# A change to a kernel

A Trainium2 kernel in raw Bass. Each change is traced through the code before it is run; then its result is given, and at the end why.

## The inputs

From the reference program:

~~~python
D_MODEL = 1024
BATCH = 1
SEQ = 512
DEPTH = 1
CHUNK = 64
HEAD_DIM = 64
CONV_GROUPS = 8
CONV_DIM = CONV_GROUPS * HEAD_DIM
RWKV_HEADS = 8
RWKV_DIM = RWKV_HEADS * HEAD_DIM
MIX_DIM = CONV_DIM + RWKV_DIM
CONV_K = 3
DECAY_RANK = 64
ICLR_RANK = 64
GATE_RANK = 160
D_FF = 2816
RWKV_COLS = 3 * RWKV_DIM + DECAY_RANK + ICLR_RANK + GATE_RANK
IN_COLS = 3 * CONV_DIM + RWKV_COLS
RMS_EPS = 1e-6
GN_EPS = HEAD_DIM * 1e-5
DEPTH_2 = 2
Q_BLOCK = 128
EPS = 1e-6
GLA_HEADS = 4
GLA_DK = 64
GLA_DV = 128
GLA_RANK = 16
GLA_TAU = 16.0
DSA_HEADS = 4
DSA_HD = 128
IDX_HEADS = 8
IDX_HD = 64
TOPK_MAX = 256
DIFF_HEADS = 4
DIFF_HD = 64
BR_W = 512
N_BRANCH = 3
N_IN = int(sum(SIZES))
SPLIT_AT = [int(s) for s in np.cumsum(SIZES)[:-1]]
F32 = jnp.float32
_drawn_inputs = setup_inputs
def setup_inputs(seed=0):
    out = dict(first_inputs(seed))
    for name, value in second_inputs(seed + 1).items():
        if name != "x":
            out[name + "_2"] = value
    return out
def setup_inputs(seed=0):
    import zlib
    import numpy as np
    out = dict(_drawn_inputs(seed))
    spreads = {}
    factors = {'w2': 2.688,
     'a0': 2.822,
     'k_k': 5.236,
     'k_a': 4.63,
     'lnx_w': 5.042,
     'lnx_b': 7.663,
     'post_mix_g': 2.888,
     'pre_ffn_g': 2.881,
     'ffn_conv_b': 4.502,
     'post_ffn_g': 4.039,
     'norm_g_2': 3.809,
     'gla_ba_2': 3.949,
     'gla_norm_g_2': 8.0,
     'dsa_qn_g_2': 8.0,
     'dsa_kn_g_2': 8.0,
     'diff_qn_g_2': 8.0,
     'diff_kn_g_2': 8.0,
     'diff_lq1_2': 4.373,
     'diff_lk1_2': 8.0,
     'diff_lq2_2': 3.369,
     'diff_lk2_2': 8.0}
    for name, (base, spread) in spreads.items():
        noise = np.random.default_rng([zlib.crc32(name.encode()), seed]).standard_normal(out[name].shape)
        drawn = base * np.exp(spread * noise) if base else spread * noise
        out[name] = __import__('jax').numpy.asarray(drawn.astype(out[name].dtype))
    for name, factor in factors.items():
        out[name] = (out[name] * factor).astype(out[name].dtype)
    return out
~~~

## The kernel

This version passes the check below. Parts that the changes do not touch are left out, as marked.

~~~python
import concourse.bass as bass
from concourse import mybir
F32 = mybir.dt.float32
F32R = mybir.dt.float32r
ALU = mybir.AluOpType
ACT = mybir.ActivationFunctionType
AX_X = mybir.AxisListType.X
P = 128
T = 512
D = 1024
TT = T // P
KT = D // P
# ... lines 13 to 16 left out
BR = 512
JT = BR // P
GN_EPS = 64 * 1e-5
DECAY = 0.6065306597126334
RS = 32
# ... lines 22 to 28 stand in the diff
    at, out = 0, {}
    for name, n in sizes:
        out[name] = at
        at += n
    return out, at
# ... lines 34 to 39 left out
class Panel:
    def __init__(self, name, pieces, kt, tokens, k0):
# ... lines 42 to 45 left out
        self.tokens = tokens
        self.w = sum(c[2] for c in pieces)
SHARED = ("seam", "w raw", "w hi half", "w hi", "w lo half", "w lo part", "w lo", "w used")
class Steps:
    def __init__(self, known=None):
        self.known = known
        self.found = {}
        self.moved = {}
class Engine:
    def __init__(self, steps, name, eng, sems):
        self.steps, self.name, self.eng, self.sems = steps, name, eng, sems
        self.done = sems.get(name)
        self.n, self.covered, self.stage = 0, {}, None
    def key(self, step):
        return step if self.stage is None or step[0] in SHARED else (self.stage, step)
    def counted(self, step):
        self.n += 1
        step = self.key(step)
        assert step not in self.steps.found, step
        self.steps.found[step] = (self.name, self.n)
    def alias(self, step, same):
        self.steps.found[self.key(step)] = self.steps.found[self.key(same)]
    def moved(self, step, name, dmas):
        self.steps.moved[name] = self.steps.moved.get(name, 0) + 16 * dmas
        step = self.key(step)
        assert step not in self.steps.found, step
        self.steps.found[step] = (name, self.steps.moved[name])
    def at(self, step):
        known = self.steps.known
        return known.found[self.key(step)][1] if known else 0
    def before(self, stage, step):
        known = self.steps.known
        return known.found[step if stage is None else (stage, step)][1] if known else 0
    def point(self, step):
        known = self.steps.known
        return self.sems[known.found[self.key(step)][0] if known else "pe"], self.at(step)
    def so_far(self):
        return self.n if self.steps.known else 0
    def wait_ge(self, sem, value):
        if self.covered.get(sem.name, 0) < value:
            self.covered[sem.name] = value
            self.eng.wait_ge(sem, value)
def lay_out(nc, A):
# ... lines 89 to 92 left out
        at = [start]
# ... lines 94 to 102 left out
    take, at = area(BASE)
# ... lines 104 to 126 left out
    take, at = area(m.arena)
# ... lines 128 to 135 left out
    m.APR = take("a_r", [P, 2, JT, T])
# ... lines 137 to 139 left out
    m.Vt = take("v_tokens", [P, TT, BR])
# ... lines 141 to 143 left out
    m.yT = take("y_feats", [P, JT, T])
# ... lines 145 to 150 left out
    m.S = take("state", [P, 2, JT, CK])
    m.stmp = take("state_tmp", [P, JT, CK])
# ... lines 153 to 157 left out
    take, at = area(shared)
# ... lines 159 to 182 left out
    take, at = area(m.low_at)
# ... lines 184 to 188 left out
    take, at = area(shared)
    bt_at = at[0]
    m.BT = [take("b_tokens0", [P, JT, P])]
    m.KT = take("k_tokens", [P, JT, P])
# ... lines 193 to 198 left out
    m.BT.append(place("b_tokens1", [P, JT, P], F32, inv_at + 8 * JT * CK))
    m.rhs = place("chunk_rhs", [P, JT, CK], F32, step_at)
    take, at = area(m.low_at)
    rb_at = at[0]
    m.RB = [take("scores_r_b0", [P, 2 * JT, CK]), place("scores_r_b1", [P, 2 * JT, CK], F32, inv_at)]
    ak_at = at[0]
    m.AK = take("scores_a_k", [P, 2 * JT, CK])
    m.Ti.append(place("inverse_step1", [P, 2, 2, JT, CK // 2], F32, at[0]))
    m.RK = take("scores_r_k", [P, 2 * JT, CK])
# ... lines 208 to 212 left out
    m.sa = place("chunk_sa", [P, BR], F32, ab_at)
    assert at[0] <= m.low_at + 4 * (JT * T + BR + T)
    take, at = area(m.APR_at)
# ... lines 216 to 226 left out
    take, at = area(m.arena)
# ... lines 228 to 233 left out
    take, at = area(m.arena)
# ... lines 235 to 252 left out
    step(q.affine_select(out=m.ident[:, :], in_=m.ident[:, :], compare_op=ALU.not_equal, fill=1.0, base=0,
                         pattern=[[-1, P]], channel_multiplier=1), "ident")
# ... lines 255 to 271 left out
        step(q.affine_select(out=m.smask_w[:, i, :], in_=m.smask_w[:, i, :], compare_op=ALU.is_ge if i else ALU.is_gt,
                        fill=0.0, base=0, pattern=[[1, P]], channel_multiplier=-1), ("table 15", i))
# ... lines 274 to 280 left out
        step(q.affine_select(out=v, in_=v, compare_op=ALU.is_ge, fill=0.0, base=-b,
                               pattern=[[-2 * b, P // (2 * b)], [0, b]], channel_multiplier=1), ("table 17", b))
    for v, b in lower:
        step(q.affine_select(out=v, in_=v, compare_op=ALU.is_ge, fill=0.0, base=2 * b - 1,
                               pattern=[[2 * b, P // (2 * b)], [0, b]], channel_multiplier=-1), ("table 18", b))
# ... lines 286 to 293 left out
def split_hi(act, m, g, n):
# ... lines 295 to 298 left out
    act.eng.activation(m.wh[:, g % 2, 0:n], m.raw[:, g % 2, 0:n], ACT.Copy).then_inc(act.done, 1)
    act.counted(("w hi", g))
def split_hi_halves(act, m, g, n):
# ... lines 302 to 304 left out
    for half in range(2):
        c = slice(n // 2 * half, n // 2 * (half + 1))
        act.wait_ge(act.done, act.so_far())
        act.eng.activation(m.wh[:, g % 2, c], m.raw[:, g % 2, c], ACT.Copy).then_inc(act.done, 1)
        act.counted(("w hi", g) if half else ("w hi half", g))
def split_hi_half(act, m, g, n, half):
# ... lines 311 to 314 left out
    act.eng.activation(m.wh[:, g % 2, c], m.raw[:, g % 2, c], ACT.Copy).then_inc(act.done, 1)
# ... lines 316 to 324 left out
def split_lo_part(eng, m, g, n, part, parts):
    c = slice(n // parts * part, n // parts * (part + 1))
    eng.wait_ge(eng.done, eng.so_far())
    eng.wait_ge(eng.sems["act"], eng.at(("w hi half", g) if 2 * part < parts else ("w hi", g)))
# ... lines 329 to 337 left out
def spare_hi(act, first, g, i):
# ... lines 339 to 341 left out
    act.eng.activation(hi[:, :], raw[:, :], ACT.Copy).then_inc(act.done, 1)
# ... lines 343 to 352 left out
    def key(self, step, *t):
        return ("seam", self.name, step) + t
# ... lines 355 to 376 left out
def seam_hi(act, m, seam, t):
    for q in range(2):
        act.wait_ge(act.done, act.so_far())
        act.wait_ge(act.sems["pe"], act.at(seam.key("turn", t, q)))
        act.eng.activation(m.hH[:, 4 * q:4 * q + 4, P * t:P * t + P],
                           m.PS[:, seam.bank(t, q), :].rearrange("p (a b) -> p a b", a=4), ACT.Copy).then_inc(act.done, 1)
        act.counted(seam.key("hi", t, q))
def seam_lo(dve, m, seam, t):
    for q in range(2):
        h = slice(4 * q, 4 * q + 4), slice(P * t, P * t + P)
# ... lines 387 to 433 left out
def quarter_sums(pe, m, out, kind, x, begin, end):
    for j in range(4):
        q = slice(RS * j, RS * j + RS)
        last = pe.eng.matmul(out[q, :], m.ind[:, kind, q], x[:, j, :], start=begin, stop=end, skip_group_check=True)
    return last
def quarter_spread(pe, m, kind, outs):
    for r in (m.rnH, m.rnL):
        for step, j, out in outs:
            q = slice(RS * j, RS * j + RS)
# ... lines 443 to 459 left out
class Banks:
    def __init__(self, pe):
        self.pe, self.reader = pe, {}
    def use(self, bank, reader):
        if bank in self.reader:
            owner, value = self.reader[bank]
            self.pe.wait_ge(self.pe.sems[owner], value)
        known = self.pe.steps.known
        self.reader[bank] = known.found[self.pe.key(reader)] if known else ("pe", 0)
def turn(pe, m, banks, step, bank, reader, blocks, rows=P, at=0):
    banks.use(bank, reader)
    m.bank[pe.key(step)] = bank
    for i, b in enumerate(blocks):
        n = b.shape[1]
        last = pe.eng.transpose(m.PS[0:n, bank, rows * i:rows * i + rows], b, m.ident[at:at + rows, at:at + rows])
    last.then_inc(pe.done, 1)
    pe.counted(step)
def project(pe, m, w, x, out, kt=KT, ks=None, opens=True):
    for k in range(kt) if ks is None else ks:
        for i, (a, b) in enumerate(((w[0], x[0]), (w[0], x[1]), (w[1], x[0]))):
            last = pe.eng.matmul(out, a(k), b(k), start=(opens and k == 0 and i == 0), stop=(k == kt - 1 and i == 2),
                                 skip_group_check=ks is not None)
    return last
def mixer(m, A, done, sems, seam):
    pe_done, act_done, dve_done, pool_done = (done[n] for n in ("pe", "act", "dve", "pool"))
    PS = m.PS
# ... lines 486 to 506 left out
    for p0, mu, dst in ((2, "mu_k", m.BK[:, 1]), (4, "mu_r", m.APR[:, 1]), (6, "mu_v", m.vq[:, :])):
# ... lines 508 to 511 left out
    def tok(s):
        return slice(CK * s, CK * s + CK)
# ... lines 514 to 527 left out
    def sync(E):
# ... lines 529 to 532 left out
        for p in range(NP):
# ... lines 534 to 549 left out
                        w_loaded[g % 2], 16)
            E.moved(("w raw", g), f"w_loaded{g % 2}", 2)
            if p == NP - 1:
                E.wait_ge(pe_done, E.at(("score 23 mm", TT - 1)))
                E.wait_ge(pe_done, E.at(("score 1 mm", TT - 1)))
# ... lines 555 to 561 stand in the diff
                                     up[:, :, DFF * h + P * i:DFF * h + P * i + P]).then_inc(up_loaded[i], 16)
                    E.moved(("w raw", NP + i), f"up_loaded{i}", 2)
                E.wait_ge(dve_done, E.at(("mix", TT - 1)))
                for t in range(TT):
                    sp.dma_start(m.x[:, t, :], A["x"][0, P * t:P * t + P, :]).then_inc(x_loaded[t], 16)
# ... lines 567 to 573 left out
    def tensor(E, banks):
        pe = E.eng
        aux = [0]
        def aux_bank(reader):
            b = 4 + aux[0] % 4
            aux[0] += 1
            banks.use(b, reader)
            return b
        def turned(step, reader, blocks, rows=P):
            b = 4 + aux[0] % 4
            aux[0] += 1
            turn(E, m, banks, step, b, reader, blocks, rows)
        def one(step, reader, lhsT, rhs):
            b = aux_bank(reader)
# ... lines 588 to 590 left out
        def panel(p, only=None):
            E.wait_ge(*E.point(("w lo", p)))
            H, L = view(m.wh, p), view(m.wl, p)
            for i in range((panels[p][2] + P - 1) // P):
# ... lines 595 to 597 left out
                b, c = 2 * (p % 2) + i, slice(P * i, P * i + n)
                banks.use(b, ("evac", p, i))
# ... lines 600 to 616 left out
        for j in range(4):
            banks.use(4 + j, ("n1", "lo", j))
# ... lines 619 to 630 left out
        c0 = slice(0, P), slice(P, 2 * P)
        for i in range(2):
            banks.use(i, ("evac", 0, i))
        banks.use(2, ("evac", 1, 0))
        E.wait_ge(act_done, E.at(("w hi half", FIRST)))
        for k in range(KT):
# ... lines 637 to 639 left out
            for i in range(2):
                pe.matmul(PS[:, i, :], H0[:, k, c0[i]], m.hH[:, k, :], start=k == 0, stop=False, skip_group_check=True)
            E.wait_ge(dve_done, E.at(("n1", "lo", k)))
            for i in range(2):
                pe.matmul(PS[:, i, :], H0[:, k, c0[i]], m.hL[:, k, :], start=False, stop=False, skip_group_check=True)
# ... lines 645 to 648 left out
        for k in range(KT):
            for x in (m.hH, m.hL):
                pe.matmul(PS[0:32, 2, :], H1[:, k, :], x[:, k, :], start=k == 0 and x is m.hH, stop=False,
                          skip_group_check=True)
        E.wait_ge(dve_done, E.at(("w lo", FIRST)))
        for i in range(2):
            for k in range(KT):
                last = pe.matmul(PS[:, i, :], L0[:, k, c0[i]], m.hH[:, k, :], start=False, stop=k == KT - 1,
                                 skip_group_check=True)
# ... lines 658 to 661 left out
        for k in range(KT):
            last = pe.matmul(PS[0:32, 2, :], L1[:, k, :], m.hH[:, k, :], start=False, stop=k == KT - 1,
                             skip_group_check=True)
# ... lines 665 to 677 left out
        panel(3, only=1)
        panel(4, only=0)
# ... lines 680 to 683 left out
        panel(4, only=1)
        panel(5, only=0)
# ... lines 686 to 692 left out
        panel(5, only=1)
# ... lines 694 to 698 left out
        panel(CONV, only=0)
# ... lines 700 to 702 left out
        panel(CONV, only=1)
        def turn_v(c):
            E.wait_ge(dve_done, E.at(("q", NZ - 1)))
            turn(E, m, banks, ("turn v", c), (1, 1, 4, 5)[c], ("v tokens", c), [m.vq[:, j, P * c:P * c + P] for j in range(JT)])
        def y_mean(t, b):
            E.wait_ge(dve_done, E.at(("y", 2 * t + 1)))
            banks.use(b, ("y centred", t))
            m.bank[E.key(("y mean", t))] = b
            pe.matmul(PS[:, b, :], m.bd[:, :], m.yT[:, :, P * t:P * t + P], start=True, stop=True).then_inc(pe_done, 1)
            E.counted(("y mean", t))
        def y_sums(t, b):
            E.wait_ge(act_done, E.at(("y sq", t)))
            banks.use(b, ("y var", t))
# ... lines 716 to 718 left out
        def y_spread(t, b):
            E.wait_ge(dve_done, E.at(("y rstd", t)))
            E.wait_ge(act_done, E.at(("spread rows", JT - 1)))
            banks.use(b, ("y scaled", t))
# ... lines 723 to 729 left out
        def fill(slot):
            steps = fill_steps[slot]
            what, t = Y_AT.get(slot, (None, 0))
            if what == "spread":
                y_spread(t, 1 - bank(*steps[0][0:2]))
            for p, i, k in steps:
                if k == 0:
                    E.wait_ge(*E.point(("w lo", p)))
                    banks.use(bank(p, i), ("evac", p, i))
                c = slice(P * i, P * i + P)
# ... lines 740 to 747 left out
            if what == "mean":
                y_mean(t, 1 - bank(*steps[-1][0:2]))
            if what == "sums":
                y_sums(t, 1 - bank(*steps[-1][0:2]))
        def out_part(q, t, ks):
            p, tt, k0 = NPROJ + q, slice(P * t, P * t + P), JT * (q // 2)
# ... lines 754 to 757 left out
        def out_mm(q, t):
            E.wait_ge(dve_done, E.at(("mix lo", q // 2, t)))
            if q < 2:
                banks.use(2 * t + q, seam.key("post out", t))
# ... lines 762 to 771 left out
        four = [(0, 0), (1, 1), (0, 1), (1, 0)]
        def half(x, l):
            return first_half(x, l)[:, 0, :, :]
        def scores_ab(c, b):
            for e in range(2):
                banks.use(b + e, ("AB", c))
            for j in range(JT):
                for d, e in four:
                    tt = tok(2 * c + d)
                    pe.matmul(PS[tok(d), b + e, CK * j:CK * j + CK], m.BK[tok(e), 0, j, tt], m.APR[tok(e), 0, j, tt],
                              start=True, stop=True)
            for j in range(JT):
                for d, e in four:
                    at = CK * (2 * c + d)
                    last = pe.matmul(PS[tok(d), b + e, 256 + CK // 2 * j:256 + CK // 2 * (j + 1)],
                                     m.APR[tok(e), 0, j, at:at + CK], m.BK[tok(e), 0, j, at:at + CK:2],
# ... lines 788 to 790 left out
        def scores_1(c, b):
            for e in range(2):
                banks.use(b + e, ("RB", c))
            for j in range(JT):
                for d, e in four:
                    tt = tok(2 * c + d)
                    last = pe.matmul(PS[tok(d), b + e, CK * j:CK * j + CK], m.BK[tok(e), 0, j, tt],
                                     m.APR[tok(e), 1, j, tt], start=True, stop=True)
            last.then_inc(pe_done, 1)
            E.counted(("score 1 mm", c))
        def scores_23(c, b):
            for e in range(2):
                banks.use(b + e, ("RK", c))
            for j in range(JT):
                for d, e in four:
                    tt = tok(2 * c + d)
                    last = pe.matmul(PS[tok(d), b + e, P * j:P * j + P], m.BK[tok(e), 1, j, tt],
                                     m.APR[tok(e), :, j, tt], start=True, stop=True)
            last.then_inc(pe_done, 1)
            E.counted(("score 23 mm", c))
        def turn_bk(c, q, b):
            turn(E, m, banks, ("turn bk", c, q), b, ("bk tokens", c, q),
                 [m.BK[:, q, j, P * c:P * c + P] for j in range(JT)])
        def turn_x(c, l):
            b = 6 + c % 2
            banks.use(b, ("XT", c, l))
# ... lines 817 to 822 left out
        def level(u, l, b):
# ... lines 824 to 827 left out
            for d in range(2):
                banks.use(b + d, ("T", u, l))
            for i in range(2 * JT):
                for d, e in four:
                    o = PS[tok(e), b + d, CK // 2 * i:CK // 2 * (i + 1)].rearrange("p (n i) -> p n i", i=1 << l)
                    last = pe.matmul(o, m.AB[2 * u + i // JT][tok(d), JT * e + i % JT, :],
                                     half(m.X[u][tok(d), i, e:e + 1, :], l), start=True, stop=True)
            last.then_inc(pe_done, 1)
            E.counted(("NX", u, l))
        def update(u, l, b):
            E.wait_ge(dve_done, E.at(("T", u, l)))
            for e in range(2):
                banks.use(b + e, ("X", u, l))
            for i in range(2 * JT):
                c, j = 2 * u + i // JT, i % JT
                if j == 0:
                    E.wait_ge(act_done, E.at(("XT", c, l)))
                for d, e in four:
                    last = pe.matmul(PS[tok(d), b + e, CK // 2 * i:CK // 2 * (i + 1)], m.XT[c][tok(e), 2 * j + d, :],
# ... lines 847 to 946 stand in the diff
            scores_ab(c, 2 + 2 * c)
        turn_v(0)
        fill(("i", 0))
        scores_ab(3, 2)
# ... lines 951 to 966 left out
            if c == 2:
                scores_23(0, 2)
                fill(("i", 3))
            turn_x(c, LEVELS)
# ... lines 971 to 995 stand in the diff
                    turn_bk(c + 1, q, TB + q)
            if ahead:
                scores_1(c + 1, TB)
            fill((s, 2))
        s = 2 * TT - 1
        state_rhs(s)
        y_mean(TT - 2, SB)
# ... lines 1003 to 1005 left out
        y_sums(TT - 2, SB)
# ... lines 1007 to 1021 left out
    def scalar(E):
# ... lines 1023 to 1057 left out
        act.activation(m.wh[:, FIRST, 0:half], m.raw[:, FIRST, 0:half], ACT.Copy).then_inc(act_done, 1)
        E.counted(("w hi half", FIRST))
        E.wait_ge(dve_done, E.at("params"))
        for j in range(KT):
            E.wait_ge(act_done, E.so_far())
            E.wait_ge(pe_done, E.at(("n1", "turn", j)))
            act.activation(m.hH[:, j, :], PS[:, 4 + j % 4, :], ACT.Copy, scale=col("pre_mix", j)).then_inc(act_done, 1)
# ... lines 1065 to 1067 left out
        act.activation(m.w1H[:, :, :], m.w1[:, :, :], ACT.Copy).then_inc(act_done, 1)
        E.counted("w1 hi")
        for i in range(2):
            E.wait_ge(act_done, E.so_far())
            E.wait_ge(pe_done, E.at("turn ind"))
            act.activation(m.indT[:, 2 * i:2 * i + 2, :].rearrange("p a b -> p (a b)"),
                           PS[:, m.bank[E.key("turn ind")], 2 * P * i:2 * P * i + 2 * P], ACT.Copy,
# ... lines 1075 to 1088 left out
        def shifted(n):
            nonlocal z
            for z in range(z, z + n):
# ... lines 1092 to 1097 left out
                act.activation(m.zs[0:rows, z % 2, 1:T + 1], PS[0:rows, bank(p, i), :], ACT.Copy,
# ... lines 1099 to 1141 left out
        for j in range(JT):
            E.wait_ge(act_done, E.so_far())
            E.wait_ge(dve_done, E.at(("kk", j)))
            act.activation(m.sq[:, j, :], m.APR[:, 0, j, :], ACT.Square).then_inc(act_done, 1)
# ... lines 1146 to 1157 left out
        def gates(j0):
            for j in (j0, j0 + 1):
                E.wait_ge(act_done, E.so_far())
                E.wait_ge(pe_done, E.at(("gate", j)))
                act.activation(m.gate[:, j, :], PS[:, m.bank[E.key(("gate", j))], :], ACT.Copy).then_inc(act_done, 1)
# ... lines 1163 to 1169 left out
        def evacuate(p, i):
            E.wait_ge(act_done, E.so_far())
            E.wait_ge(pe_done, E.at(("panel", p, i)))
            act.activation(m.gB[:, i, :], PS[:, bank(p, i), :], ACT.Copy).then_inc(act_done, 1)
# ... lines 1174 to 1178 left out
        def v_tokens(c):
            E.wait_ge(act_done, E.so_far())
            E.wait_ge(pe_done, E.at(("turn v", c)))
            act.activation(m.Vt[:, c, :], PS[:, m.bank[E.key(("turn v", c))], :], ACT.Copy).then_inc(act_done, 1)
            E.counted(("v tokens", c))
        def y_square(t):
            E.wait_ge(act_done, E.so_far())
            E.wait_ge(dve_done, E.at(("y centred", t)))
            act.activation(m.ysq[:, :, :], m.yT[:, :, P * t:P * t + P], ACT.Square).then_inc(act_done, 1)
# ... lines 1188 to 1193 left out
        def mix_hi(kind, part, t0, t1):
            tt, src = slice(P * t0, P * t1), (m.ya, m.yT)[kind]
# ... lines 1196 to 1198 left out
            act.activation(m.hH[:, JT * kind:JT * kind + JT, tt], src[:, :, tt], ACT.Copy).then_inc(act_done, 1)
            E.counted(("mix hi", kind, part))
# ... lines 1201 to 1213 left out
        def spread_rows():
            E.wait_ge(act_done, E.so_far())
            E.wait_ge(pe_done, E.at(("rn spread", JT - 1)))
            act.activation(m.spreadY[:, :, :].rearrange("p j n -> p (j n)"), m.rnH[:, :].bitcast(F32), ACT.Copy,
# ... lines 1218 to 1220 left out
            for j in range(JT):
                q = slice(RS * j, RS * j + RS)
                act.activation(m.spreadY[q, j, :], m.indT[q, HALF_Q, :].bitcast(F32), ACT.Copy).then_inc(act_done, 1)
                E.counted(("spread rows", j))
        def gate_scaled(j):
            E.wait_ge(act_done, E.so_far())
            E.wait_ge(dve_done, E.at(("bonus gated", j)))
            act.activation(m.gate[:, j, :], m.gate[:, j, :], ACT.Copy, scale=col("lnx_w", j)).then_inc(act_done, 1)
            E.counted(("gate scaled", j))
        def odd_ident(u):
            E.wait_ge(act_done, E.so_far())
            x = m.id64[:, 1:CK:2]
            act.activation(m.X[u][:, :, :, 1:CK:2].rearrange("p a e n -> p (a e) n"),
                           bass.AP(tensor=x.tensor, offset=x.offset, ap=[x.ap[0], [0, 4 * JT], x.ap[1]]),
                           ACT.Copy).then_inc(act_done, 1)
            E.counted(("X odd", u))
        def bk_tokens(c, q):
            E.wait_ge(act_done, E.so_far())
            E.wait_ge(pe_done, E.at(("turn bk", c, q)))
            dst = m.KT if q else m.BT[c % 2]
            act.activation(dst[:, :, :].rearrange("p j n -> p (j n)"), PS[:, m.bank[E.key(("turn bk", c, q))], :],
                           ACT.Copy).then_inc(act_done, 1)
            E.counted(("bk tokens", c, q))
        def inverse_t(c, l):
            E.wait_ge(act_done, E.so_far())
            E.wait_ge(pe_done, E.at(("XT mm", c, l)))
# ... lines 1247 to 1258 stand in the diff
            E.wait_ge(pe_done, E.at(("sa mm", s)))
            act.activation(m.sa[tok(d), :].rearrange("p (a n) -> p a n", a=2), PS[tok(d), TB:TB + 2, 0:256],
                           ACT.Copy).then_inc(act_done, 1)
            E.counted(("sa", s))
# ... lines 1263 to 1270 stand in the diff
            for p in ended:
                for part in range(2):
                    split_hi_half(E, m, p + 2, KT * PW, part)
        E.wait_ge(dve_done, E.at(("q", NZ - 1)))
        v_tokens(0)
# ... lines 1276 to 1285 left out
            if l == 2:
                spread_rows()
            if l >= LEVELS - 1:
                split_hi_half(E, m, 11, KT * PW, l - LEVELS + 1)
        for q in range(2):
# ... lines 1291 to 1297 stand in the diff
            y_state(s)
            hi_halves(panel_ends((s, 0)))
            gates_out((s, 1))
            y_parts((s, 1))
            if d == 0 and c < TT - 1:
# ... lines 1303 to 1307 left out
            gates_out((s, 2))
            y_parts((s, 2))
            for f in (0, 2):
                for j in GATED_AT.get((s, f), ()):
# ... lines 1312 to 1318 stand in the diff
        y_square(TT - 2)
        mix_hi(0, 1, 1, 2)
        mix_hi(0, 2, 2, 4)
        split_hi_half(E, m, NPROJ + 1, KT * PW, 0)
# ... lines 1323 to 1334 left out
    def vector(E):
# ... lines 1336 to 1344 left out
        for g in range(2):
# ... lines 1346 to 1350 left out
            for step, c in (("xn a", slice(0, D // 2)), ("xn", slice(D // 2, D))):
# ... lines 1352 to 1364 left out
        def first_lo(h):
            c = slice(half * h, half * h + half)
# ... lines 1367 to 1394 left out
        def shifted(n):
            nonlocal z
            for _ in range(n):
# ... lines 1398 to 1406 left out
                if p in (2, 3):
                    j = z - 4
                    E.wait_ge(dve_done, E.so_far())
                    dve.tensor_scalar(m.APR[:, 0, j, :], m.BK[:, 1, j, :], col("k_k", j), None,
# ... lines 1411 to 1421 left out
        def bonus_in(j):
            E.wait_ge(dve_done, E.so_far())
            dve.scalar_tensor_tensor(m.sq[:, j, :], m.BK[:, 1, j, :], col("r_k", j), m.APR[:, 1, j, :], ALU.mult,
# ... lines 1425 to 1441 left out
        def prep_rk(j):
# ... lines 1443 to 1448 left out
            dve.tensor_tensor(r(m.APR[:, 1, j, :]), r(m.APR[:, 1, j, :]), Ep[:, :, 1:CK + 1], ALU.mult)
            dve.tensor_tensor(r(m.BK[:, 1, j, :]), r(m.BK[:, 1, j, :]), Em[:, :, 1:CK + 1], ALU.mult).then_inc(dve_done, 1)
            E.counted(("prep rk", j))
        def kk_normed(j):
            E.wait_ge(dve_done, E.so_far())
            E.wait_ge(pe_done, E.at(("rn spread", j)))
            dve.tensor_tensor(m.APR[:, 0, j, :], PS[:, m.bank[E.key(("rn spread", j))], :], m.APR[:, 0, j, :],
                              ALU.mult).then_inc(dve_done, 1)
            E.counted(("kkn", j))
        def prep(j):
            E.wait_ge(dve_done, E.so_far())
            dve.tensor_tensor(m.BK[:, 0, j, :], m.BK[:, 0, j, :], m.APR[:, 0, j, :], ALU.mult).then_inc(dve_done, 1)
            E.counted(("kk a", j))
            E.wait_ge(dve_done, E.so_far())
            dve.tensor_tensor(r(m.APR[:, 0, j, :]), r(m.APR[:, 0, j, :]), m.Ep[j][:, :, 0:CK], ALU.mult)
# ... lines 1464 to 1524 left out
        dve.memset(m.S[:, 0, :, :], 0.0).then_inc(dve_done, 1)
        E.counted("S 0")
# ... lines 1527 to 1551 left out
        def y_tile(t):
            return m.yT[:, :, P * t:P * t + P]
# ... lines 1554 to 1604 left out
        def mix_lo(kind, part, t0, t1, tiles):
            tt, src = slice(P * t0, P * t1), (m.ya, m.yT)[kind]
            k = slice(JT * kind, JT * kind + JT)
            E.wait_ge(dve_done, E.so_far())
            E.wait_ge(act_done, E.at(("mix hi", kind, part)))
            dve.tensor_tensor(m.hL[:, k, tt], src[:, :, tt], m.hH[:, k, tt].bitcast(F32),
                              ALU.subtract).then_inc(dve_done, 1)
            E.counted(("mix lo part", kind, part))
            for t in tiles:
                E.alias(("mix lo", kind, t), ("mix lo part", kind, part))
# ... lines 1615 to 1664 left out
        def scores_1(c, b):
            E.wait_ge(dve_done, E.so_far())
            E.wait_ge(pe_done, E.at(("score 1 mm", c)))
            dve.tensor_tensor(pairs(m.RB[c % 2][:, :, :]), heads(PS[:, b:b + 2, 0:256]), over_heads(m.smask[:, 1, :]),
                              ALU.mult).then_inc(dve_done, 1)
            E.counted(("RB", c))
        def scores_23(c, b):
            E.wait_ge(dve_done, E.so_far())
            E.wait_ge(pe_done, E.at(("score 23 mm", c)))
            for i, (name, dst) in enumerate((("AK", m.AK), ("RK", m.RK))):
# ... lines 1675 to 1689 left out
            E.wait_ge(pe_done, E.at(("dX", u, l)))
            x = m.X[u][:, :, :, :].rearrange("p a e (n h i) -> p a e n h i", h=2, i=i)[:, :, :, :, 0, :]
            dve.tensor_tensor(x, PS[:, b:b + 2, 0:256].rearrange("p e (a n i) -> p a e n i", a=2 * JT, i=i), x,
                              ALU.add).then_inc(dve_done, 1)
            E.counted(("X", u, l))
# ... lines 1695 to 1709 stand in the diff
            E.wait_ge(pe_done, E.at(("y state mm", s)))
            dve.tensor_tensor(m.S[:, 1 - s % 2, :, :], m.stmp[:, :, :],
                              m.fac[:, :, s:s + 1].to_broadcast([P, JT, CK]), ALU.mult).then_inc(dve_done, 1)
            E.counted(("S", s))
        def y_out(s):
# ... lines 1715 to 1722 stand in the diff
            first_level(c, 2 + 2 * (c % 3))
        for n in range(3):
            ready(("i", n))
            from_products(("i", n))
        for l in range(1, LEVELS):
# ... lines 1728 to 1737 left out
        for s in range(2 * TT - 1):
            c, d = divmod(s, 2)
            ahead = d == 1 and c < TT - 1
            rhs_out(s)
            if ahead:
                scores_23(c + 1, TB)
# ... lines 1744 to 1750 left out
            if ahead:
                scores_1(c + 1, TB)
# ... lines 1753 to 1786 left out
def ffn(m, A, done, sems, seam, after, base):
    pe_done, act_done, dve_done, pool_done = (done[n] for n in ("pe", "act", "dve", "pool"))
    PS = m.PS
# ... lines 1790 to 1831 left out
    def tensor(E, banks):
        pe = E.eng
        def up(p, i, tt, last):
# ... lines 1835 to 1837 left out
            c, b = slice(P * i, P * i + P), 2 * (p % 2) + i
            if tt.start == 0:
                banks.use(b, ("conv", p, i))
# ... lines 1841 to 1847 left out
        for half in range(2):
            for q in range(2):
                E.wait_ge(dve_done, E.at(seam.key("lo", 2 * half + q, 1)))
            tt = slice(PW * half, PW * half + PW)
# ... lines 1852 to 1858 left out
        for p in range(2, FT):
            E.wait_ge(dve_done, E.at(("w lo", base + p)))
            for i in range(2):
                up(p, i, slice(0, T), True)
        def down(kk, t, k):
            H, L = dn_view(m.wh, kk % 2), dn_view(m.wl, kk % 2)
            tt = slice(P * t, P * t + P)
            for n in range(2):
                cc = slice(T * n, T * n + T)
                if kk == 0 and k == 0:
                    banks.use(2 * t + n, after.key("post out", t))
                for i, (g, w) in enumerate(((m.gH, H), (m.gL, H), (m.gH, L))):
                    last = pe.matmul(PS[:, 2 * t + n, :], g[:, kk % 2, k, tt], w[:, k, cc],
                                     start=(kk == 0 and k == 0 and i == 0), stop=(kk == DN - 1 and k == 1 and i == 2),
                                     skip_group_check=True)
# ... lines 1874 to 1897 left out
    def scalar(E):
# ... lines 1899 to 1911 left out
        def split_third(p):
# ... lines 1913 to 1915 left out
            act.activation(m.wh[:, p % 2, :], m.raw[:, p % 2, :], ACT.Copy).then_inc(act_done, 1)
# ... lines 1917 to 1929 left out
        for kk in range(2, DN):
# ... lines 1931 to 1935 left out
            act.activation(m.gH[:, kk % 2, :, :], m.G[:, 2 * kk:2 * kk + 2, :], ACT.Copy).then_inc(act_done, 1)
# ... lines 1937 to 2002 left out
COL, N_IN = numbered(_WIDTHS)
# ... lines 2004 to 2015 left out
    at = [m.arena]
# ... lines 2017 to 2071 left out
    at[0], end = m.fcol_at, at[0]
# ... lines 2073 to 2081 left out
def layer(m, A, out, done, sems, l, base, seam, after):
    pe_done, act_done, dve_done, pool_done = (done[n] for n in ("pe", "act", "dve", "pool"))
    PS = m.PS
# ... lines 2085 to 2088 left out
    def add(name, pieces, kt=KT, tokens=False, k0=0):
# ... lines 2090 to 2108 left out
    bq, bk, bv, bz = full("bq", 2), full("bk", 2), token_pair("bv", "w_in_2", COL["bv"]), full("bz", 2)
# ... lines 2110 to 2163 left out
        at = P * sum(range(2, i + 1))
# ... lines 2165 to 2243 left out
    def tensor(E, banks):
# ... lines 2245 to 2249 left out
        def panel(p, only=None, half=None):
# ... lines 2251 to 2350 left out
        def values(u, pf):
            h, i = units[u]
            E.wait_ge(act_done, E.at((pf + "pt", u)))
            o = start((pf + "pv", u), 7, (pf + "out", u))
            for k in range(i + 1):
                last = pe.matmul(o[:, 0:P], m.V[:, k, P * h:P * h + P], m.PT[:, u % 2, P * k:P * k + P],
                                 start=(k == 0), stop=(k == i))
            last.then_inc(pe_done, 1)
            E.counted((pf + "pv", u))
# ... lines 2360 to 2429 left out
        for f in range(2):
            o = [start(("o", 2 * f + e), 4 + 2 * f + e, ("gla sq", 2 * f + e)) for e in range(2)]
            E.wait_ge(dve_done, E.at(("S", f, CH - 1)))
# ... lines 2433 to 2459 left out
        panel(mergeA, only=0)
# ... lines 2461 to 2492 left out
        panel(mergeC, only=0)
# ... lines 2494 to 2528 left out
    def scalar(E):
        act = E.eng
        def high(p):
            if p < NP:
# ... lines 2533 to 2535 left out
                act.activation(m.wh[:, (base + p) % 2, 0:size(p)], m.raw[:, (base + p) % 2, 0:size(p)],
                               ACT.Copy).then_inc(act_done, 1)
                E.counted(("w hi", base + p))
        def evac(p, i):
# ... lines 2540 to 2544 left out
            if p == lows:
                act.activation(m.ikf[0:64, :], PS[0:64, b, :], ACT.Copy).then_inc(act_done, 1)
                E.counted("ik low")
                act.activation(m.ikf[64:P, :], PS[0:64, b, :], ACT.Copy).then_inc(act_done, 1)
# ... lines 2549 to 2604 left out
        def probs_t(u, pf):
# ... lines 2606 to 2611 left out
            act.activation(m.PT[:, u % 2, 0:vis], PS[:, 6, 0:vis], ACT.Copy).then_inc(act_done, 1)
            E.counted((pf + "pt", u))
        def head_out(u, pf):
# ... lines 2615 to 2617 left out
            act.activation(m.O[:, h, P * i:P * i + P], PS[:, 7, 0:P], ACT.Copy).then_inc(act_done, 1)
# ... lines 2619 to 2630 left out
        def branch_hi(tag, ready):
            for h in range(NH):
                E.wait_ge(act_done, E.so_far())
                E.wait_ge(dve_done, E.at((ready, h)))
                act.activation(m.yH[:, h, :], m.O[:, h, :], ACT.Copy).then_inc(act_done, 1)
                E.counted((tag, h))
        def token_evac(p):
            for t in order(p):
                E.wait_ge(act_done, E.so_far())
                E.wait_ge(pe_done, E.at(("Lpanel", p, t)))
                act.activation(tokdst[p][:, t, :], PS[:, bank(p, t), :], ACT.Copy).then_inc(act_done, 1)
# ... lines 2642 to 2721 left out
        for h in range(NH):
            E.wait_ge(act_done, E.so_far())
            E.wait_ge(pe_done, E.at(("o", h)))
            act.activation(m.O[:, h, :], PS[:, 4 + h, :], ACT.Copy, scale=lname("gla")).then_inc(act_done, 1)
# ... lines 2726 to 2807 left out
        def merged_hi(j):
            E.wait_ge(act_done, E.so_far())
            E.wait_ge(dve_done, E.at(("gated", mergeB, j)))
            act.activation(m.hH[:, j, :], m.mg[:, j, :], ACT.Copy).then_inc(act_done, 1)
# ... lines 2812 to 3199 left out
    m.PS = nc.alloc_psum_tensor("psum", [P, 8, T], F32)
    m.bank = {}
# ... lines 3202 to 3245 left out
def kernel(**inputs):
# ... lines 3247 to 3250 left out
    def write(known):
# ... lines 3252 to 3258 left out
        steps = Steps(known)
        program(nc, A, out, steps)
        return nc, arrays, steps
    _, _, known = write(None)
# ... lines 3263 to 3265 left out
~~~

## The check

Each version is built for the chip and then run in the instruction-level simulator with its race detector on. The run must end, and the outputs must be finite and agree with the reference within bounds. A version can fail by a data race, a semaphore race, a deadlock, NaN or inf, wrong values, a read of memory that it has not written, or a refusal by the build. The simulator fills memory that was never written with NaN and refuses most reads of bytes that still belong to an earlier tile.

## Change 1, to the kernel above

~~~diff
--- before.py
+++ after.py
@@ -22,7 +22,7 @@
 HALF_Q, HALF_K, ALL_Q, ALL_K = range(4)
 LEVELS = 6
 CK = 64
-TB, SB, YB, KR = 2, 4, 5, 6
+TB, SB, KR = 2, 4, 6
 DFF = 2816
 FT = DFF // P
 def numbered(sizes):
@@ -555,7 +555,7 @@
                 E.wait_ge(pe_done, E.at(("turn bk", TT - 1, 1)))
                 for i in range(2):
                     if i:
-                        E.wait_ge(pe_done, E.at(("y mm", 2 * TT - 1)))
+                        E.wait_ge(pe_done, E.at(("state mm", 2 * TT - 1)))
                     up = A["w_up"][0].rearrange("(k q) n -> q k n", q=P)
                     for h in range(2):
                         sp.dma_start(m.first_up[i][0][:, :].rearrange("p (k n) -> p k n", k=KT)[:, :, P * h:P * h + P],
@@ -847,100 +847,81 @@
                                      m.Ti[u][tok(e), d, i // JT, j, :], start=True, stop=True)
             last.then_inc(pe_done, 1)
             E.counted(("dX", u, l))
-        def kav(c, d):
-            if d == 0:
-                E.wait_ge(dve_done, E.at(("AK", c)))
-                E.wait_ge(act_done, E.at(("v tokens", c)))
-                for e in range(2):
-                    banks.use(KR + e, ("rhs", 2 * c + 1, e))
-            else:
-                E.wait_ge(pe_done, E.at(("kav mm", c, 0)))
+        def kav(c):
+            E.wait_ge(dve_done, E.at(("AK", c)))
+            E.wait_ge(act_done, E.at(("v tokens", c)))
+            banks.use(KR, ("y state", 2 * c + 1, 1))
+            banks.use(KR + 1, ("rhs", 2 * c + 1))
+            for j in range(JT):
+                for d, e in four:
+                    last = pe.matmul(PS[tok(e), KR + d, CK * j:CK * j + CK], m.AK[tok(d), JT * e + j, :],
+                                     m.Vt[tok(d), c, CK * (2 * j + e):CK * (2 * j + e) + CK], start=(j == 0), stop=False,
+                                     skip_group_check=True)
+            last.then_inc(pe_done, 1)
+            E.counted(("kav mm", c))
+        def state_rhs(s):
+            d = s % 2
+            E.wait_ge(pe_done, E.at(("kav mm", s // 2)))
+            E.wait_ge(dve_done, E.at(("S", s - 1) if s else "S 0"))
+            if s:
+                E.wait_ge(act_done, E.at(("y state", s - 1, 1)))
             for j in range(JT):
                 for e in range(2):
-                    last = pe.matmul(PS[tok(e), KR + e, 256 * d + CK * j:256 * d + CK * j + CK],
-                                     m.AK[tok(d), JT * e + j, :], m.Vt[tok(d), c, CK * (2 * j + e):CK * (2 * j + e) + CK],
-                                     start=(d == 0 and j == 0), stop=False, skip_group_check=True)
+                    last = pe.matmul(PS[tok(e), KR + d, CK * j:CK * j + CK], m.APR[tok(e), 0, j, tok(s)],
+                                     m.S[tok(e), s % 2, j, :], start=False, stop=True, skip_group_check=True)
+                for e in range(2):
+                    state = pe.matmul(PS[tok(1 - e), KR + 1 - d, 256 + CK * j:256 + CK * j + CK], m.S[tok(e), s % 2, j, :],
+                                      m.APR[tok(e), 1, j, tok(s)], start=False, stop=True, skip_group_check=True)
             last.then_inc(pe_done, 1)
-            E.counted(("kav mm", c, d))
-        def state_rhs(s):
-            d = s % 2
-            E.wait_ge(pe_done, E.at(("kav mm", s // 2, 1)))
-            E.wait_ge(dve_done, E.at(("S", s - 1) if s else "S 0"))
+            E.counted(("rhs mm", s))
+            state.then_inc(pe_done, 1)
+            E.counted(("y state mm", s))
+        def values(c):
+            E.wait_ge(dve_done, E.at(("RK", c)))
+            for q in range(2):
+                E.wait_ge(act_done, E.at(("bk tokens", c, q)))
+            for d in range(2):
+                banks.use(SB + d, ("y", 2 * c + d))
             for j in range(JT):
-                for e in range(2):
-                    last = pe.matmul(PS[tok(e), KR + e, 256 * d + CK * j:256 * d + CK * j + CK],
-                                     m.APR[tok(e), 0, j, tok(s)], m.S[tok(e), s % 2, j, :], start=False, stop=True,
+                v = lambda d, e: m.Vt[tok(d), c, CK * (2 * j + e):CK * (2 * j + e) + CK]
+                for d, e in four:
+                    if 2 * c + d < 2 * TT - 1:
+                        pe.matmul(PS[tok(e), SB + d, CK * j:CK * j + CK], m.KT[tok(d), j, tok(e)], v(d, e),
+                                  start=(j == 0), stop=False, skip_group_check=True)
+                for d, e in four:
+                    last = pe.matmul(PS[tok(e), SB + d, 256 + CK * j:256 + CK * j + CK], v(d, e),
+                                     m.RK[tok(d), JT * e + j, :], start=(j == 0 and 2 * c + d == 2 * TT - 1), stop=False,
                                      skip_group_check=True)
             last.then_inc(pe_done, 1)
-            E.counted(("rhs mm", s))
-        def values(c, step):
-            if step == 0:
-                E.wait_ge(dve_done, E.at(("RK", c)))
-                for q in range(2):
-                    E.wait_ge(act_done, E.at(("bk tokens", c, q)))
-                banks.use(SB, ("S add", 2 * c))
-                banks.use(YB, ("y", 2 * c))
-            else:
-                E.wait_ge(pe_done, E.at(("values mm", c, 0)))
-            for j in range(JT):
-                for e in range(2):
-                    d = step
-                    v = [m.Vt[tok(i), c, CK * (2 * j + e):CK * (2 * j + e) + CK] for i in range(2)]
-                    if 2 * c + d < 2 * TT - 1:
-                        pe.matmul(PS[tok(e), SB, 256 * d + CK * j:256 * d + CK * j + CK], m.KT[tok(d), j, tok(e)], v[d],
-                                  start=(step == 0 and j == 0), stop=False, skip_group_check=True)
-                    d = 1 - step
-                    last = pe.matmul(PS[tok(e), YB, 256 * d + CK * j:256 * d + CK * j + CK], v[d],
-                                     m.RK[tok(d), JT * e + j, :], start=(step == 0 and j == 0), stop=False,
-                                     skip_group_check=True)
-            last.then_inc(pe_done, 1)
-            E.counted(("values mm", c, step))
+            E.counted(("values mm", c))
         def state_sa(s):
             c, d = divmod(s, 2)
             E.wait_ge(act_done, E.at(("XT", c, LEVELS)))
-            E.wait_ge(dve_done, E.at(("rhs", s, 0)))
-            E.wait_ge(act_done, E.at(("rhs", s, 1)))
+            E.wait_ge(dve_done, E.at(("rhs", s)))
             for e in range(2):
                 banks.use(TB + e, ("sa", s))
-            for j in range(JT):
-                for e in range(2):
-                    last = pe.matmul(PS[tok(e), TB + e, 256 + CK * j:256 + CK * j + CK], m.S[tok(e), s % 2, j, :],
-                                     m.APR[tok(e), 1, j, tok(s)], start=True, stop=True)
-            last.then_inc(pe_done, 1)
-            E.counted(("y state mm", s))
             for j in range(JT):
                 for e in range(2):
                     last = pe.matmul(PS[tok(d), TB + e, CK * j:CK * j + CK], m.XT[c][tok(e), 2 * j + d, :],
                                      m.rhs[tok(e), j, :], start=True, stop=True)
             last.then_inc(pe_done, 1)
             E.counted(("sa mm", s))
-            for e in range(2):
-                banks.reader[TB + e] = E.steps.known.found[E.key(("y state", s, e))] if E.steps.known else ("pe", 0)
         def state_out(s):
             c, d = divmod(s, 2)
-            E.wait_ge(pe_done, E.at(("values mm", c, 1)))
+            E.wait_ge(pe_done, E.at(("values mm", c)))
             E.wait_ge(act_done, E.at(("sa", s)))
             sa = lambda j, e: m.sa[tok(d), CK * (JT * e + j):CK * (JT * e + j) + CK]
+            for j in range(JT):
+                for e in range(2):
+                    last = pe.matmul(PS[tok(e), SB + d, 256 + CK * j:256 + CK * j + CK], sa(j, e),
+                                     m.RB[c % 2][tok(d), JT * e + j, :], start=False, stop=True, skip_group_check=True)
             if s < 2 * TT - 1:
-                if d:
-                    E.wait_ge(dve_done, E.at(("S add", s - 1)))
                 for j in range(JT):
                     for e in range(2):
-                        last = pe.matmul(PS[tok(e), SB, 256 * d + CK * j:256 * d + CK * j + CK],
-                                         m.BT[c % 2][tok(d), j, tok(e)], sa(j, e), start=False, stop=True,
-                                         skip_group_check=True)
-                last.then_inc(pe_done, 1)
-                E.counted(("S mm", s))
-                banks.reader[SB] = E.steps.known.found[E.key(("S add", s))] if E.steps.known else ("pe", 0)
-            if d:
-                E.wait_ge(dve_done, E.at(("y", s - 1)))
-            for j in range(JT):
-                for e in range(2):
-                    last = pe.matmul(PS[tok(e), YB, 256 * d + CK * j:256 * d + CK * j + CK], sa(j, e),
-                                     m.RB[c % 2][tok(d), JT * e + j, :], start=False, stop=True, skip_group_check=True)
+                        last = pe.matmul(PS[tok(e), SB + d, CK * j:CK * j + CK], m.BT[c % 2][tok(d), j, tok(e)], sa(j, e),
+                                         start=False, stop=True, skip_group_check=True)
             last.then_inc(pe_done, 1)
-            E.counted(("y mm", s))
-            banks.reader[YB] = E.steps.known.found[E.key(("y", s))] if E.steps.known else ("pe", 0)
+            E.counted(("state mm", s))
         for before in [("prep", j) for j in range(JT)]:
             E.wait_ge(*E.point(before))
         for c in range(3):
@@ -971,25 +952,20 @@
         scores_1(0, 4)
         turn_bk(0, 0, TB)
         turn_bk(0, 1, TB + 1)
-        kav(0, 0)
-        kav(0, 1)
+        kav(0)
         for s in range(2 * TT - 1):
             c, d = divmod(s, 2)
             ahead = d == 1 and c < TT - 1
             state_rhs(s)
             if d == 0:
-                values(c, 0)
+                values(c)
             if ahead:
                 scores_23(c + 1, TB)
             fill((s, 0))
-            if d == 0:
-                values(c, 1)
             state_sa(s)
-            if ahead:
-                kav(c + 1, 0)
             fill((s, 1))
             if ahead:
-                kav(c + 1, 1)
+                kav(c + 1)
             state_out(s)
             if d == 0 and c < TT - 1:
                 for q in range(2):
@@ -1247,12 +1223,6 @@
             act.activation(m.XT[c][:, :, :].rearrange("p h n -> p (h n)"), PS[:, m.bank[E.key(("XT mm", c, l))], :],
                            ACT.Copy).then_inc(act_done, 1)
             E.counted(("XT", c, l))
-        def rhs_out(s):
-            E.wait_ge(act_done, E.so_far())
-            E.wait_ge(pe_done, E.at(("rhs mm", s)))
-            act.activation(m.rhs[64:P, :, :], PS[64:P, KR + 1, 256 * (s % 2):256 * (s % 2) + 256].rearrange(
-                "p (j n) -> p j n", j=JT), ACT.Copy).then_inc(act_done, 1)
-            E.counted(("rhs", s, 1))
         def state_sa(s):
             d = s % 2
             E.wait_ge(act_done, E.so_far())
@@ -1263,8 +1233,9 @@
         def y_state(s):
             for e in range(2):
                 E.wait_ge(act_done, E.so_far())
-                E.wait_ge(pe_done, E.at(("sa mm", s)))
-                act.activation(m.yT[tok(e), :, tok(s)], PS[tok(e), TB + e, 256:512].rearrange("p (j n) -> p j n", j=JT),
+                E.wait_ge(pe_done, E.at(("y state mm", s)))
+                act.activation(m.yT[tok(e), :, tok(s)],
+                               PS[tok(1 - e), KR + 1 - s % 2, 256:512].rearrange("p (j n) -> p j n", j=JT),
                                ACT.Copy).then_inc(act_done, 1)
                 E.counted(("y state", s, e))
         def hi_halves(ended):
@@ -1291,7 +1262,6 @@
             bk_tokens(0, q)
         for s in range(2 * TT - 1):
             c, d = divmod(s, 2)
-            rhs_out(s)
             gates_out((s, 0))
             y_parts((s, 0))
             state_sa(s)
@@ -1312,7 +1282,6 @@
                     gate_scaled(j)
             hi_halves(panel_ends((s, 2)))
         s = 2 * TT - 1
-        rhs_out(s)
         mix_hi(0, 0, 0, 1)
         state_sa(s)
         y_state(s)
@@ -1695,15 +1664,13 @@
         def rhs_out(s):
             E.wait_ge(dve_done, E.so_far())
             E.wait_ge(pe_done, E.at(("rhs mm", s)))
-            dve.tensor_copy(m.rhs[0:64, :, :], PS[0:64, KR, 256 * (s % 2):256 * (s % 2) + 256].rearrange(
-                "p (j n) -> p j n", j=JT)).then_inc(dve_done, 1)
-            E.counted(("rhs", s, 0))
-        def part(s):
-            return slice(256 * (s % 2), 256 * (s % 2) + 256)
+            dve.tensor_copy(m.rhs[:, :, :], PS[:, KR + s % 2, 0:256].rearrange("p (j n) -> p j n", j=JT)).then_inc(
+                dve_done, 1)
+            E.counted(("rhs", s))
         def state_next(s):
             E.wait_ge(dve_done, E.so_far())
-            E.wait_ge(pe_done, E.at(("S mm", s)))
-            dve.tensor_tensor(m.stmp[:, :, :], PS[:, SB, part(s)].rearrange("p (j n) -> p j n", j=JT),
+            E.wait_ge(pe_done, E.at(("state mm", s)))
+            dve.tensor_tensor(m.stmp[:, :, :], PS[:, SB + s % 2, 0:256].rearrange("p (j n) -> p j n", j=JT),
                               m.S[:, s % 2, :, :], ALU.add).then_inc(dve_done, 1)
             E.counted(("S add", s))
             E.wait_ge(dve_done, E.so_far())
@@ -1715,8 +1682,9 @@
             y = m.yT[:, :, tok(s)]
             E.wait_ge(dve_done, E.so_far())
             E.wait_ge(act_done, E.at(("y state", s, 1)))
-            E.wait_ge(pe_done, E.at(("y mm", s)))
-            dve.tensor_tensor(y, PS[:, YB, part(s)].rearrange("p (j n) -> p j n", j=JT), y, ALU.add).then_inc(dve_done, 1)
+            E.wait_ge(pe_done, E.at(("state mm", s)))
+            dve.tensor_tensor(y, PS[:, SB + s % 2, 256:512].rearrange("p (j n) -> p j n", j=JT), y,
+                              ALU.add).then_inc(dve_done, 1)
             E.counted(("y", s))
         E.wait_ge(pool_done, E.at(("masks", 1, LEVELS - 1)))
         for c in range(TT):
~~~

### Trace

1. Hunks in the diff's order.
 - `YB` goes. Banks are TB=2,3, SB=4,5, KR=6,7.
 - sync: `first_up[1]` waits `("state mm", 7)` in place of `("y mm", 7)`.
 - PE: `kav(c)` becomes one step with bank `KR + d`. `state_rhs` gains the y-state products in bank `KR + 1 - d`, columns 256:512, partitions `tok(1 - e)`. `values(c)` is one step over `SB + d`. `state_sa` loses the y-state products. `state_out` uses `SB + d` and one increment.
 - PE loop: one `kav` and one `values` call per chunk.
 - ACT: `rhs_out` goes; `y_state` reads the KR banks and writes `yT`.
 - DVE: `rhs_out` covers 128 partitions; `state_next` and `y_out` read `SB + s%2`.

2. Written-bits in the KR banks. `kav(c)` has `start=(j == 0)` for each of `four`, so bank 6 and bank 7 are each opened on partitions 0:64 and 64:128. The Trainium skill's page "PSUM — Partial Sum Buffer" says such a matmul clears the bits of the whole 2 KiB bank on the quadrants written, and a later one without it overwrites where bits are clear. Does every y-state product, all `start=False`, meet clear bits? s=0 writes bank 7 columns 256:512; s=1 writes bank 6 columns 256:512. `kav(1)` clears both, then s=2 writes bank 7 and s=3 bank 6. For s=6 and s=7, `kav(3)` has cleared them. Each half is written once per clearing. The rhs products accumulate on columns 0:256, whose bits kav set. The arithmetic holds.

3. Bits in the SB banks. For c=0, j=0 the KT products open banks 4 and 5 on both halves; the y products then overwrite columns 256:512, and at j=1..3 all other columns are still clear. For c=3, d=1, the KT product is skipped (7 is not below 7), and the y product has `start` true at j=0, once per e. No second start falls in an open bank × quadrant. `state_out` adds to both halves; s=7 adds only the y half, and `last` is set by the first loop.

4. Row tiles. The removed waits on `("kav mm", c, 0)` and `("values mm", c, 0)` kept different row tiles apart in one bank. Are they still needed? kav uses rows `tok(d)` for bank `KR + d` only; values uses `KT[tok(d)]`, `v(d, e)` and `RK[tok(d)]` for bank `SB + d` only; `state_out` keeps rows `tok(d)` there. In `state_rhs`, row tile e writes bank KR+d at `tok(e)` and bank KR+1-d at `tok(1 - e)`, so no bank × quadrant receives two row tiles. Against kav, `E.wait_ge(pe_done, E.at(("kav mm", s // 2)))` separates them. Against the previous `state_rhs`, the wait on `("S", s - 1)` follows completion of `state mm` s-1, later in PE order.

5. PE writes against readers of banks 6 and 7. At s=0, DVE reads bank 6 while PE may still write the last y-state products in bank 7; ACT reads bank 7 after `("y state mm", 0)`. These are different banks. At s=1, rhs products go to bank 7: ACT's read is closed by `E.wait_ge(act_done, E.at(("y state", s - 1, 1)))`. The y-state products go to bank 6: DVE's `rhs` 0 precedes `S` 0 on DVE's chained counter, which is waited. At `kav(1)`, bank 6 waits `y state` 1 and bank 7 waits `rhs` 1; `rhs` 1 itself follows y state 0 through `rhs mm` 1. DVE's older read of bank 6, `rhs` 0, is also behind. Same at s=3 and s=5. There is no kav after s=7.

6. First use: `kav(0)` finds banks 6 and 7 through `banks.use`, whose reader is the final `XT` entry of `turn_x`. This closes.

7. SB readers. Does recording only `("y", 2 * c + d)` cover `S add`? `values(1)` follows `state_rhs(2)`, which waited `S` 1, hence both S adds. The y readers of banks 4 and 5 are waited by `banks.use`. Removed waits on `S add` s-1 and `y` s-1 in `state_out`: at s=1 PE writes bank 5 while DVE may read bank 4. Different banks. Values at s=6 opens both banks for y 6 and y 7.

8. Tail: `y_mean(TT - 2, SB)` after `state_rhs(7)` now opens bank 4, which held y 6. `banks.use(4, ...)` waits `y` 6, and y 7 is in bank 5. Could this deadlock? y 6 needs `state mm` 6 and `y state` 6, both issued earlier in the loop. The exact place of DVE's `y_out(6)` is in left-out lines; nothing printed puts it behind `y mean`. Remaining tail banks are also left out.

9. TB banks. The override to `y state` is gone. Only ACT's `sa` reads TB now, and `banks.use(TB + e, ("sa", s))` records it. `turn_bk(c+1, q, TB + q)` and `scores_23` wait on it. This closes.

10. Counts. In `state_rhs` the last rhs product (j=3, e=1) precedes the last state product, so the increments arrive in the counted order. The TensorE page states that matmuls complete in program order. Each key is counted once. `last` is the rhs product, `state` the other. `y state mm` no longer sits in `state_sa`, so there is no duplicate.

11. Operands. ACT reads PSUM partitions 64:128 and writes `yT` 0:64 for e=0. The kept line `act.activation(m.ikf[64:P, :], PS[0:64, b, :]` makes the same kind of shift. Orientation: S[tok(e)] lands on `tok(1 - e)`, and ACT takes `PS[tok(1 - e)]` back to `yT[tok(e)]`; columns 256+64j match `(j n)`. DVE's `rhs` reads one PSUM input, 128 × 256, into m.rhs. The old row split matches kav's output halves, now both in bank KR+d.

12. SBUF reuse. m.rhs overwrite at s waits `rhs mm` s, after `sa mm` s-1 in PE order. AK overwrite for c+1 waits `score 23 mm`, behind `kav mm` c. The S overwrite keeps `E.wait_ge(pe_done, E.at(("y state mm", s)))`. ACT's removed `rhs_out` carried a wait on `rhs mm` s; `state_sa` waits the later `sa mm`, while `gates_out` and `y_parts` reads shown have own producer waits. For `mix_hi(0, 0, 0, 1)` the waits are in left-out lines.

13. Cycles. `state_rhs(s)` waits ACT's y state s-1, which sits after ACT's `state_sa(s-1)`; both need only earlier PE steps. `kav(c+1)` needs AK c+1, made by DVE after `rhs` s and `score 23 mm`, before `state mm` s is asked for. No cycle appears. `("state mm", 7)` in sync is PE's last read of sa and RB.

14. Forecast: no fault follows from the printed lines. The riskiest new access is the rhs accumulation at s+1 into the bank ACT reads for y state s, closed by the wait on `("y state", s - 1, 1)`. The residual doubt is the left-out tail and any unseen use of a removed name. A pass is expected.

Verdict before the run: it passes the check (chance of passing: 86 in 100).

### Result

The version passed the check. It also gave the right result on a Trainium2 chip.

## Why change 1 passed

A near version failed with a data race:

~~~text
PsumBankConflict: PSUM bank conflict (core 0): PE WRITE(psum) and the earlier Activation READ(psum) both use PSUM bank 7, partitions 0-31, and nothing orders them: the earlier instruction is Activation instruction #136 and engine PE is only synchronized with Activation instructions through #134.
Prior Instruction I-11698 : ACT Activation wait:S[act_done]>=115 out=[dt.float32@y_feats_76_set+131072:[[2048, 64], [512, 4], [1, 64]]] in=[dt.float32@psum_set+3840:[[4096, 64], [1, 256]], 0, 1, 0] func=ActivationFunctionType.Copy  update:S[act_done]++1
[cut]
~~~

From that version to this one:

~~~diff
--- before.py
+++ after.py
@@ -864,4 +864,6 @@
             E.wait_ge(pe_done, E.at(("kav mm", s // 2)))
             E.wait_ge(dve_done, E.at(("S", s - 1) if s else "S 0"))
+            if s:
+                E.wait_ge(act_done, E.at(("y state", s - 1, 1)))
             for j in range(JT):
                 for e in range(2):
~~~

The easiest place to break is `state_rhs(1)`. The s=0 y-state products lie in bank `KR + 1 - 0` = 7, columns 256:512, and ACT's `y_state(0)` reads them there. At s=1 the rhs products go to bank `KR + 1` = 7, columns 0:256. The columns are disjoint, but the bank and the quadrants are the same.

The wait on `("S", s - 1)` does not cover that read. It reaches ACT only through `("sa", 0)`, which ACT issues before `y_state(0)`. The line that closes it is `E.wait_ge(act_done, E.at(("y state", s - 1, 1)))` under `if s:`.

The near version lacks exactly that wait. Its message names ACT #136 with input `psum_set+3840`, which is 7·512 + 256, on 64 partitions from 0. Its output at +131072 is 64·2048, so partition 64: `y state` (0, 1). PE was synchronized only through #134, likely `sa` 0. The PE instruction is cut; likely it is an rhs product of s=1.

The deciding rule is in the message and on the PSUM page: two engines must be ordered by bank and quadrant, even for disjoint columns. The near version on a chip is not run; the page says colliding reads mostly return wrong data.

The trace in hindsight. Step 5 decided it, and step 14 named the same access as the riskiest. Step 9 has two false claims. "Only ACT's `sa` reads TB now": ACT's `bk_tokens` and DVE's `scores_23` and `scores_1` also read banks 2 and 3. "`turn_bk(c+1, q, TB + q)` and `scores_23` wait on it": `turn_bk` does, but `scores_23(c + 1, TB)` meets the entry `("bk tokens", c + 1, q)` left by `turn_bk` one step before. ACT issues that after `sa`, so the order holds. Step 13 omits that `kav(c+1)` also waits for `y state` s; ACT needs only earlier PE steps there. Steps 6, 8, 12 and 14 leaned on left-out lines. The pass settles the tail and removed-name doubts for the check, and the chip run gave the right result.

To carry over. When a product moves into a PSUM bank that another accumulation will use on the next step, check that the next PE write waits for the last reader of any column of that bank in the quadrants it writes, since a wait on an earlier step of the same reader does not cover it.
